# A change to a kernel

A Trainium2 kernel in Tile. Each change is traced through the code before it is run; then its result is given, and at the end why.

## The inputs

From the reference program:

~~~python
D_MODEL = 1024
BATCH = 1
SEQ = 512
DEPTH = 1
HEAD_DIM = 128
DN_HEADS = D_MODEL // 256
DN_WIDTH = DN_HEADS * HEAD_DIM
CONV_WIDTH = 4
CHUNK = 64
SWA_GROUPS = ((128, 1), (512, 4), (2048, 16))
N_GROUPS = 3
SWA_HEADS = D_MODEL // 256
SWA_WIDTH = SWA_HEADS * HEAD_DIM
ROPE_DIM = HEAD_DIM // 4
ROPE_THETA = 500000.0
N_BRANCHES = 2
EPS = 1e-6
NEG_INF = -1e30
IN_SIZES = (3 * DN_WIDTH, DN_WIDTH, DN_HEADS, DN_HEADS,
            N_GROUPS * SWA_WIDTH, N_GROUPS * SWA_WIDTH, N_GROUPS * SWA_WIDTH, SWA_WIDTH,
            N_BRANCHES * D_MODEL)
IN_COLS = sum(IN_SIZES)
DEPTH_2 = 2
N_MEM = 256
GRID_W = 64
Q_BLOCK = 128
NEG_INF_2 = -1e30
D_FF = 2816
MLA_HEADS = 8
MLA_Q_LORA = 256
MLA_KV_LORA = 128
MLA_NOPE = 64
MLA_ROPE = 32
MLA_QK = MLA_NOPE + MLA_ROPE
MLA_V = 64
ROPE_THETA_2 = 10000.0
SWA_HEADS_2 = 4
SWA_KV_HEADS = 2
SWA_GROUP = SWA_HEADS_2 // SWA_KV_HEADS
SWA_DH = 64
SWA_WINDOW = 128
NA_HEADS = 4
NA_DH = 64
NA_KR = 8
NA_KC = 16
MEM_HEADS = 4
def setup_inputs(seed=0):
    out = dict(first_inputs(seed))
    for name, value in second_inputs(seed + 1).items():
        if name != "x":
            out[name + "_2"] = value
    return out
def setup_inputs(seed=0):
    import zlib
    import numpy as np
    out = dict(_drawn_inputs(seed))
    spreads = {}
    factors = {'norm_w': 3.901,
     'dn_dt_bias': 8.0,
     'dn_norm_w': 5.719,
     'q_norm_w': 8.0,
     'k_norm_w': 8.0,
     'ffn1_norm_2': 4.515,
     'mla_q_norm_2': 6.844,
     'mla_kv_norm_2': 3.129,
     'mla_q_gain_2': 6.515,
     'mla_k_gain_2': 6.236,
     'swa_q_gain_2': 8.0,
     'swa_k_gain_2': 8.0,
     'swa_sink_2': 6.525,
     'na_q_gain_2': 8.0,
     'na_k_gain_2': 8.0,
     'mem_norm_x_2': 8.0,
     'mem_norm_m_2': 8.0,
     'mem_q_gain_2': 8.0,
     'mem_k_gain_2': 8.0,
     'ffn2_norm_2': 7.004}
    for name, (base, spread) in spreads.items():
        noise = np.random.default_rng([zlib.crc32(name.encode()), seed]).standard_normal(out[name].shape)
        drawn = base * np.exp(spread * noise) if base else spread * noise
        out[name] = __import__('jax').numpy.asarray(drawn.astype(out[name].dtype))
    for name, factor in factors.items():
        out[name] = (out[name] * factor).astype(out[name].dtype)
    return out
~~~

## The kernel

This version passes the check below. Parts that the changes do not touch are left out, as marked.

~~~python
from contextlib import ExitStack
import numpy as np
import concourse.bass as bass
import concourse.tile as tile
from concourse import mybir
F32 = mybir.dt.float32
F32R = mybir.dt.float32r
BF16 = mybir.dt.bfloat16
AF = mybir.ActivationFunctionType
OP = mybir.AluOpType
AX = mybir.AxisListType
T = 512
D = 1024
KD = D // 128
L2 = 2
FF = 2816
NFF = FF // 128
HFF = NFF // 2
EPS = 1e-6
NEG = -1e30
CH = 2176
def _cols(v, n):
    return np.ascontiguousarray(v.reshape(n, 128).T)
def _ktile(w):
    k, c = w.shape
    return np.ascontiguousarray(w.reshape(k // 128, 128, c).transpose(1, 0, 2)).reshape(128, -1)
def _chunks(w, width):
    return np.stack([_ktile(w[:, i:i + width]) for i in range(0, w.shape[1], width)])
class Packer:
    def __init__(self):
        self.parts, self.at, self.n = [], {}, 0
    def add(self, name, a):
        a = np.asarray(a, np.float32).reshape(128, -1)
        self.at[name] = (self.n, a.shape[1])
        self.parts.append(a)
        self.n += a.shape[1]
    def array(self):
        return np.ascontiguousarray(np.concatenate(self.parts, axis=1))
def _rows(v):
    v = np.asarray(v, np.float32).reshape(1, -1)
    return np.broadcast_to(v, (128, v.shape[1]))
def _rope_tables(theta):
    inv = np.float32(1) / (np.float32(theta) ** (np.arange(0, 32, 2, dtype=np.float32) / np.float32(32)))
    if theta == 500000.0:
        inv = np.float32(theta) ** (-np.arange(0, 32, 2, dtype=np.float32) / np.float32(32))
    ang = np.arange(T, dtype=np.float32)[:, None] * inv[None, :]
    return np.cos(ang).astype(np.float32), np.sin(ang).astype(np.float32)
def _masks_first():
    l = np.arange(128)[:, None]
# ... lines 50 to 52 left out
    for delta in (3, 2, 1, 0, -1, -2, -3):
# ... lines 54 to 57 left out
        else:
            ok = (df >= 1) & (df <= 32)
        parts.append(ok)
    parts.append(df >= 0)
    parts.append((df >= 0) & (df % 4 == 0))
    return np.where(np.stack(parts, 1), np.float32(0), np.float32(NEG)).reshape(128, -1)
def _masks_inverse():
    a = np.arange(128)
    same = (a[:, None] // 64) == (a[None, :] // 64)
    parts = [np.where(same & (a[:, None] <= a[None, :]), 0.0, NEG)]
    for b in (1, 2, 4, 8, 16, 32):
        m = ((a[:, None] // (2 * b)) == (a[None, :] // (2 * b))) & (a[:, None] // b > a[None, :] // b)
        parts.append(np.where(m, -1.0, 0.0))
        if b == 1:
            parts.append(np.where(m.T, -1.0, 0.0))
    return np.stack(parts, 1).reshape(128, 1024)
MASKS = {"maskT": 0, "M1": 1, "M1T": 2, "M2": 3, "M4": 4, "M8": 5, "M16": 6, "M32": 7}
def _bias_swa():
    q = np.arange(128)[:, None, None]
    h = np.arange(4)[None, :, None]
    k = np.arange(384)[None, None, :] - 128
    dist = np.abs(q - k)
    slope = (2.0 ** (-2.0 * (h + 1))).astype(np.float32)
    return np.where(dist <= 128, -slope * dist.astype(np.float32), np.float32(NEG)).astype(np.float32).reshape(128, -1)
# ... lines 82 to 95 left out
def prep(I):
    I = {k: np.asarray(v) for k, v in I.items()}
    A = {}
# ... lines 99 to 105 left out
    for l in range(L2):
# ... lines 107 to 110 left out
        for n, d in (("mla", 64), ("swa", 64), ("na", 64), ("mem", 64)):
            for s in "qk":
                g = I[f"{n}_{s}_gain_2"][l]
                if n == "mla":
# ... lines 115 to 126 left out
    p.add("alog", _rows(np.tile(I["dn_a_log"][0], 4)))
    p.add("dt", _rows(np.tile(I["dn_dt_bias"][0], 4)))
# ... lines 129 to 135 left out
    A["cb"] = _masks_inverse()
    p.add("mask", _masks_first())
    c, s = _rope_tables(500000.0)
    cc = np.concatenate([c, c], 1).reshape(128, 4, 32)
    ss = np.concatenate([-s, s], 1).reshape(128, 4, 32)
    p.add("cos", cc)
    p.add("sin", ss)
    A["c1"] = p.array()
    P1 = p
    p = Packer()
    p.add("swab", _bias_swa())
    c, s = _rope_tables(10000.0)
    p.add("cos", np.concatenate([c, c], 1).reshape(4, 128, 32).transpose(1, 0, 2))
    p.add("sin", np.concatenate([-s, s], 1).reshape(4, 128, 32).transpose(1, 0, 2))
    A["c2"] = p.array()
    P2 = p
    w = I["w_in"][0]
    ba = np.zeros((D, 128), np.float32)
    ba[:, :8] = w[:, 2048:2056]
    A["w_ba"] = _ktile(ba)
    A["w_qkv"] = _chunks(w[:, :1536], 256)
    A["w_dnz"] = _chunks(w[:, 1536:2048], 256)
    o = 2056
    sw = w[:, o:o + 4608].reshape(D, 3, 3, 4, 128).transpose(0, 3, 1, 2, 4).reshape(D, 4608)
    A["w_swa"] = _chunks(sw, 256)
    o += 4608
    A["w_swz"] = _chunks(w[:, o:o + 512], 256)
    o += 512
    A["w_gate"] = _chunks(w[:, o:o + 2048], 256)
    A["w_bdn"] = _chunks(I["w_branch_dn"][0], 512)
    A["w_bsw"] = _chunks(I["w_branch_swa"][0], 512)
    A["w_out"] = _chunks(I["w_out"][0], 256)
    for l in range(L2):
        for n in ("ffn1", "ffn2"):
            w = I[f"{n}_w_in_2"][l]
            w = np.concatenate([w[:, :FF].reshape(D, NFF, 128), w[:, FF:].reshape(D, NFF, 128)], axis=2).reshape(D, -1)
            A[f"{n}_a{l}"] = _chunks(w, 256)
            w = I[f"{n}_w_out_2"][l]
            A[f"{n}_b{l}"] = np.concatenate([_chunks(w[:FF // 2], 128), _chunks(w[FF // 2:], 128)])
        w = I["w_mix_in_2"][l]
        A[f"mixq{l}"] = _ktile(w[:, :256])
        A[f"mixkv{l}"] = _ktile(w[:, 256:384])
        sq = w[:, 416:672].reshape(D, 4, 64)[:, [0, 2, 1, 3]].reshape(D, 256)
        za = np.concatenate([w[:, 384:416], sq, w[:, 672:928]], axis=1)
        A[f"mixA{l}"] = _chunks(za, 272)
        A[f"mixN{l}"] = _chunks(w[:, 928:], 256)
        w = I["mla_w_uq_2"][l]
        A[f"uq{l}"] = np.stack([_ktile(w[:, :384]), _ktile(w[:, 384:])])
        A[f"ukv{l}"] = I["mla_w_ukv_2"][l].reshape(128, 2, 4, 2, 64).transpose(1, 0, 3, 2, 4).reshape(2, 128, 512)
        w = I["w_mix_out_2"][l]
        A[f"mixo_mla{l}"] = _chunks(w[:512], 256)
        A[f"mixo_swa{l}"] = _chunks(w[512:768], 512)
        A[f"mixo_na{l}"] = _chunks(w[768:], 512)
        A[f"memq{l}"] = _chunks(I["mem_w_q_2"][l], 256)
        A[f"memkv{l}"] = _chunks(I["mem_w_kv_2"][l], 256)
        A[f"memo{l}"] = _ktile(I["mem_w_o_2"][l])
        A[f"nab{l}"] = _bias_na(I["na_rel_bias_2"][l])
    A = {k: np.ascontiguousarray(v, np.float32) for k, v in A.items()}
    return A, (P0.at, P1.at, P2.at)
class Prog:
    def __init__(self, ctx, tc, A, at, O):
        self.tc, self.nc, self.A, self.at, self.O = tc, tc.nc, A, at, O
        P = lambda n, b, **k: ctx.enter_context(tc.tile_pool(name=n, bufs=b, **k))
# ... lines 199 to 207 left out
        PS = bass.MemoryType.PSUM
        self.q_acc = P("acc", 3, space=PS)
        self.q_s = P("ss", 2, space=PS)
        self.q_t = P("st", 3, space=PS)
        self.due, self.clock, self.bg = [], 0, []
        self.room(768, raw=3, k=1, p=3, pt=2)
    def room(self, width, **pools):
        if self.scope:
            self.scope.close()
        self.scope = self.ctx.enter_context(ExitStack())
        self.width = width
        for name, bufs in pools.items():
            setattr(self, f"p_{name}", self.scope.enter_context(self.tc.tile_pool(name=f"{name}{width}", bufs=bufs)))
    def start(self):
        self.cst = self.const("cst", self.at[0])
        self.ident = self.c("ident")
        self.ones = self.c("ones")
        self.half = self.p_c.tile([128, 1], F32, name="half")
        self.nc.vector.memset(self.half, -0.5)
    def later(self, n, fn, *a):
        self.due.append((self.clock + n, len(self.due), fn, a))
    def tick(self, steps=1):
        self.clock += 1
        while True:
            run = [d for d in self.due if d[0] <= self.clock]
            if not run:
                break
            d = min(run, key=lambda d: d[0])
            self.due.remove(d)
            d[2](*d[3])
        for _ in range(steps):
            self.step()
    def step(self):
        while self.bg:
            try:
                next(self.bg[0])
                return True
            except StopIteration:
                self.bg.pop(0)
        return False
    def flush(self):
        while self.due:
            self.tick(0)
        while self.step():
            pass
    def const(self, name, at, pool=None):
        n = self.A[name].shape[1]
        t = (pool or self.p_c).tile([128, n], F32, name=name, tag=name)
        self.nc.sync.dma_start(t, self.A[name])
        return t, at
    def c(self, name, src=None):
        t, at = src or self.cst
        o, n = at[name]
        return t[:, o:o + n]
    def b(self, dt=F32):
        return self.p_b.tile([128, 512], dt, name="b", tag="b")
    def p(self):
        return self.p_p.tile([128, self.width], F32, name="p", tag="p")
    def pt(self, dt=F32):
        return self.p_pt.tile([128, self.width], dt, name="pt", tag="pt")
    def x4(self, dt=F32R):
        return self.p_x.tile([128, 4, 512], dt, name="x", tag="x")
    def h(self, dt=F32):
        return self.p_h.tile([128, 4, 512], dt, name="h", tag="h")
    def acc(self):
        return self.q_acc.tile([128, 512], F32, name="acc", tag="acc")
    def ss(self):
        return self.q_s.tile([128, 512], F32, name="ss", tag="ss")
    def st(self):
        return self.q_t.tile([128, 512], F32, name="st", tag="st")
    def small(self, n=32):
        assert n <= 32
        return self.p_s.tile([128, 32], F32, name="s", tag="s", bufs=17)[:, :n]
    def chunk3(self, ap, k, parts=1, low=None):
        nc = self.nc
        low = low or nc.vector
        c = ap.shape[1] // k
        per = k if k * c <= CH // 2 else -(-k // 2)
        hi, lo = [], []
        for k0 in range(0, k, per):
            m = min(per, k - k0) * c
            h = self.p_w.tile([128, CH // 2], F32R, name="wh", tag="wh")
            l = self.p_w.tile([128, CH // 2], F32R, name="wl", tag="wl")
            r = self.p_raw.tile([128, CH // 2], F32, name="raw", tag="raw")
            nc.sync.dma_start(r[:, :m], ap[:, k0 * c:k0 * c + m])
            for i in range(parts):
                s = slice(i * m // parts, (i + 1) * m // parts)
                nc.scalar.activation(h[:, s], r[:, s], AF.Copy)
                low.tensor_tensor(l[:, s], r[:, s], h[:, s].bitcast(F32), op=OP.subtract)
            hi += [h[:, o:o + c] for o in range(0, m, c)]
            lo += [l[:, o:o + c] for o in range(0, m, c)]
        return hi, lo
    def split(self, src, hi, lo, scale=None):
        nc = self.nc
        if scale is None:
            nc.scalar.activation(hi, src, AF.Copy)
            nc.vector.tensor_tensor(lo, src, hi.bitcast(F32), op=OP.subtract)
        else:
            nc.scalar.activation(hi, src, AF.Copy, scale=scale)
            nc.vector.scalar_tensor_tensor(lo, src, scale, hi.bitcast(F32), op0=OP.mult, op1=OP.subtract)
    def gemm_f(self, ps, wh, wl, c0, c1, x, first=True, last=True):
        mm = self.nc.tensor.matmul
        n = len(x)
        for k, (xh, xl) in enumerate(x):
            a, b = wh[k][:, c0:c1], wl[k][:, c0:c1]
            mm(ps, a, xh, start=first and k == 0, stop=False)
            mm(ps, a, xl, start=False, stop=False)
            mm(ps, b, xh, start=False, stop=last and k == n - 1)
    def gemm_f2(self, pa, pb, wh, wl, c0, x, late=1):
        mm = self.nc.tensor.matmul
        n = len(x)
        for ks in (range(n - late), range(n - late, n)):
            for ps, c in ((pa, c0), (pb, c0 + 128)):
                for k in ks:
                    a, b = wh[k][:, c:c + 128], wl[k][:, c:c + 128]
                    mm(ps, a, x[k][0], start=k == 0, stop=False, skip_group_check=True)
                    mm(ps, a, x[k][1], start=False, stop=False, skip_group_check=True)
                    mm(ps, b, x[k][0], start=False, stop=k == n - 1, skip_group_check=True)
    def gemm_t(self, ps, x, sel, wh, wl, c0, c1, ks=None):
        mm = self.nc.tensor.matmul
        n = len(x)
        part = dict(skip_group_check=True) if ks else {}
        for k in ks or range(n):
            a, b = sel(x[k][0]), sel(x[k][1])
            mm(ps, a, wh[k][:, c0:c1], start=k == 0, stop=False, **part)
            mm(ps, a, wl[k][:, c0:c1], start=False, stop=False, **part)
            mm(ps, b, wh[k][:, c0:c1], start=False, stop=k == n - 1, **part)
    def turn(self, ps, src, n=4):
        for i in range(n):
            self.nc.tensor.transpose(ps[:, i * 128:(i + 1) * 128], src(i), self.ident)
    def rsqrt(self, out, ms, scale, eps=EPS):
        n = ms.shape[1]
        self.nc.vector.tensor_scalar(out, ms, scale, eps, op0=OP.mult, op1=OP.add)
        self.nc.gpsimd.tensor_tensor(out, out, self.half.to_broadcast([128, n]), op=OP.pow)
    def norm_split(self, xt, gain, out=None, n=T, parts_first=False):
        return Norm(self, xt, gain, out, n, parts_first)
    def col_sums(self, acc, sels):
        ps = self.st()
        for i, s in enumerate(sels):
            self.nc.tensor.matmul(ps[:, i:i + 1], s(acc), self.ones[:, 0:1], start=True, stop=True)
        return ps[:, :len(sels)]
    def row_ps(self, cols):
        ps = self.ss()
        for i in range(4):
            self.nc.tensor.matmul(ps[:, i * 128:(i + 1) * 128], cols[:, i:i + 1].to_broadcast([128, 128]),
                                  self.ident, start=True, stop=True)
        return ps
    def row(self, cols, R=None):
        ps = self.row_ps(cols)
        if R is None:
            R = self.p_r.tile([128, 512], F32, name="R", tag="R")
        self.nc.scalar.activation(R, ps, AF.Copy)
        return R
    def piped(self, items, lag=2):
        n = len(items)
        for i in range(n + lag + 1):
            for stage, j in ((1, i - lag), (0, i), (2, i - lag - 1)):
                if 0 <= j < n:
                    items[j][stage]()
            yield
    def pipe(self, items, lag=2, steps=1):
        for _ in self.piped(items, lag):
            self.tick(steps)
class Norm:
    def __init__(self, g, xt, gain, out=None, n=T, parts_first=False):
        self.g, self.acc, self.parts, self.n = g, None, [], n
        for k in range(KD):
# ... lines 375 to 377 left out
            g.split(xt(k), xh, xl, gain[:, k:k + 1])
            self.parts.append((xh, xl))
            if not parts_first:
                self.acc = self.add(self.acc, xt(k), None)
# ... lines 382 to 384 left out
        self._rc = self._R = None
    def add(self, acc, x, scale, engine=None):
        g, nc = self.g, self.g.nc
        sq = g.b()[:, :self.n]
        if scale is None:
            nc.scalar.activation(sq, x, AF.Square)
        else:
            nc.scalar.activation(sq, x, AF.Square, scale=scale)
        if acc is None:
            return sq
        (engine or nc.gpsimd).tensor_tensor(acc, acc, sq, op=OP.add)
        return acc
    def cols(self, extra=()):
        if self._rc is None:
            g = self.g
            sels = [nat(i) for i in range(self.n // 128)] + list(extra)
            self._rc = g.p_s.tile([128, 8], F32, name="rc", tag="rc", bufs=3)[:, :len(sels)]
            g.rsqrt(self._rc, g.col_sums(self.acc, sels), 1.0 / D)
        return self._rc
    def row(self):
        if self._R is None:
            self._R = self.g.row(self.cols())
        return self._R
def nat(i):
    return lambda t: t[:, i * 128:(i + 1) * 128]
def mod4(r):
    return lambda t: t[:, r:T:4]
def by_col(t):
    return t.rearrange("p (r c) -> p c r", r=8)
def bc(col, n):
    return col[:, :, None].to_broadcast([128, col.shape[1], n])
def tview(xt):
    return lambda k: xt[k // 4][:, k % 4]
def hs(h):
    return slice(h * 128, (h + 1) * 128)
def v3(t):
    return t.rearrange("p (h i) -> p h i", h=4)
def first_block(g):
    nc, A = g.nc, g.A
    xt = [g.h(), g.h()]
    X = tview(xt)
# ... lines 426 to 434 left out
    C = lambda n: g.c(n, c1)
    cb = g.p_k.tile([128, 8, 128], BF16, name="cb", tag="cb")
# ... lines 437 to 440 left out
    CB = lambda n: cb[:, MASKS[n]][:, None].to_broadcast([128, 4, 128])
    identb = g.p_k.tile([128, 128], BF16, name="identb", tag="identb")
# ... lines 443 to 445 left out
    col = g.p_s.tile([128, 12, 16], F32, name="col", bufs=1)
# ... lines 447 to 450 left out
    def rates():
        rc = norm.cols([mod4(i) for i in range(4)])
        R = norm.row()
        ba = g.b()
        nc.vector.tensor_tensor(ba[:8], psba[:8], R[:8], op=OP.mult)
        g.later(1, rates2, ba)
    def rates2(ba):
        ps = g.st()
# ... lines 459 to 472 left out
    def decays():
        ps = g.st()
        nc.tensor.matmul(ps[:, 0:16], C("tri"), cv(GG), start=True, stop=True)
        nc.tensor.matmul(ps[:, 16:32], C("suf"), cv(GG), start=True, stop=True)
        nc.scalar.activation(col[:, EGC:EGC + 2].rearrange("p a b -> p (a b)"), ps[:, :32], AF.Exp)
        nc.vector.tensor_tensor(cv(FK), cv(EGC), cv(BETA), op=OP.mult)
# ... lines 479 to 508 left out
    S = {}
    egl = g.p_s.tile([128, 4, 2, 4], F32, name="egl", bufs=1)
# ... lines 511 to 530 left out
    def values():
        S["vb"] = g.h()
        for p in range(4):
            ps = g.st()
            g.turn(ps, lambda h: qkv[2][:, h, hs(p)])
            nc.vector.tensor_tensor(v3(S["vb"][:, p]), v3(ps), bc(cp(BETA, p), 128), op=OP.mult)
            yield
    def decay(p):
        G = g.b()
        nc.gpsimd.tensor_tensor(v3(G), C("tri")[:, None].to_broadcast([128, 4, 128]), bc(cp(GG, p), 128), op=OP.mult)
        return G
    def between(p):
        G = decay(p)
        yield
        ps = g.ss()
        nc.tensor.matmul(ps, C("suf"), G, start=True, stop=False)
        nc.tensor.matmul(v3(ps), identb, CB("maskT"), start=False, stop=True)
        dts[p] = g.b()
        nc.scalar.activation(dts[p], ps, AF.Exp)
    def gram(name, p, rhs):
        if name not in S:
            S[name] = g.h()
        ps = g.ss()
        for h in range(4):
            nc.tensor.matmul(ps[:, hs(h)], qkv[1][:, h, hs(p)], rhs[:, h, hs(p)], start=True, stop=True)
        nc.vector.tensor_tensor(S[name][:, p], ps, dts[p], op=OP.mult)
    def key_grams():
        for p in range(4):
            yield from between(p)
            yield
            gram("N", p, S["kb"])
        S.pop("kb")
    def query_grams():
        S["qe"] = g.h()
        G = decay(0)
        for p in range(4):
# ... lines 567 to 572 left out
            if p < 3:
                G = decay(p + 1)
# ... lines 575 to 591 left out
    rc, R = norm.cols(), norm.row()
# ... lines 593 to 597 left out
    for p in range(4):
        N = N4[:, p]
        Ts[p], Us[p] = T4[:, p], g.b()
        ps = g.st()
# ... lines 602 to 607 left out
    def part(t, b, i):
        return t.rearrange("p (h n two b) -> p h n two b", h=4, two=2, b=b)[:, :, :, i]
    def packed(ps, b):
        return ps[:, :256].rearrange("p (h n b) -> p h n b", h=4, b=b)
    def inv_mm(ps, lhsT, rhs):
        for h in range(4):
            nc.tensor.matmul(ps[:, h], lhsT[:, hs(h)], rhs[:, h], start=True, stop=True)
    def inv_x(p, b):
        ps = packed(g.ss(), b)
        inv_mm(ps, N4[:, p], part(Ts[p], b, 0))
        m = cb[:, MASKS[f"M{b}"]].rearrange("p (n two b) -> p n two b", two=2, b=b)[:, :, 0]
        nc.vector.tensor_tensor(part(Xs[p], b, 0), ps, m[:, None].to_broadcast([128, 4, 64 // b, b]), op=OP.mult)
    def inv_tu(p, b):
        X = Xs.pop(p)
# ... lines 622 to 648 left out
    for _ in inverse():
        g.tick()
    g.flush()
    qkv.clear()
    nw4 = g.h()
    for p in range(4):
        ps = g.ss()
        for h in range(4):
            nc.tensor.matmul(ps[:, hs(h)], S["kbg"][:, p, hs(h)], Us[p][:, hs(h)], start=True, stop=True)
        nc.scalar.activation(nw4[:, p], ps, AF.Copy, scale=-1.0)
    S.pop("kbg")
    z4, dnT = g.h(), g.h()
    dng = C("dng")
    def scan():
        St = None
        for p in range(4):
            U = Us.pop(p)
# ... lines 666 to 670 left out
            for c in range(2):
# ... lines 672 to 675 left out
                if not first:
                    for h in range(4):
                        nc.tensor.matmul(psv[r, hs(h)], nw4[:, p, hc(h)], St[:, hs(h)], start=False, stop=True, skip_group_check=True)
                nc.scalar.activation(vn[r], psv[r], AF.Copy)
                if not last:
                    Sn = g.p()[:, :512]
# ... lines 682 to 699 left out
            sq = g.b()
            nc.scalar.activation(sq, pso, AF.Square)
            ms, f = g.small(8), g.small(4)
            rq = cp(RQ, p)
            nc.vector.reduce_sum(ms[:, 0:4], v3(sq), axis=AX.X)
            nc.vector.tensor_tensor(ms[:, 4:8], rq, rq, op=OP.mult)
            nc.vector.tensor_tensor(ms[:, 0:4], ms[:, 0:4], ms[:, 4:8], op=OP.mult)
            g.rsqrt(f, ms[:, 0:4], 1.0 / 128)
            nc.vector.tensor_tensor(f, f, rq, op=OP.mult)
            o = g.b()
            nc.vector.tensor_tensor(v3(o), v3(pso), bc(f, 128), op=OP.mult)
            nc.gpsimd.tensor_tensor(o, o, z4[:, p], op=OP.mult)
            g.later(4, finish, p, o)
    def finish(p, o):
        ps = g.st()
        g.turn(ps, lambda h: o[:, hs(h)])
        dst = dnT.rearrange("p h (r l) -> p h r l", r=4)[:, :, :, p * 32:p * 32 + 32]
        nc.scalar.activation(dst, ps.rearrange("p (h l r) -> p h r l", h=4, r=4), AF.Copy)
    for half in range(2):
        wh, wl = g.chunk3(A["w_dnz"][half], 8)
        for p in range(4):
            ps = g.acc()
            g.gemm_t(ps[:, :256], x, nat(p), wh, wl, 0, 256)
            z = z4[:, p, half * 256:half * 256 + 256]
            nc.scalar.activation(z, ps[:, :256], AF.Silu, scale=rc[:, p:p + 1])
            zv = z.rearrange("p (h d) -> p h d", h=2)
            nc.gpsimd.tensor_tensor(zv, zv, dng[:, None].to_broadcast([128, 2, 128]), op=OP.mult)
            if half == 0 and p == 0:
                g.bg.append(scan())
            g.tick()
    zs4 = g.h()
    xm, xm4 = [g.b() for k in range(4)], None
    for half in range(2):
        wh, wl = g.chunk3(A["w_swz"][half], 8)
        if half == 0:
            xm4 = g.h()
            for k in range(KD):
                xm.append(xm4[:, k - 4]) if k >= 4 else None
                nc.sync.dma_start(xm[k], A["xm"][k])
        for j in range(2):
# ... lines 740 to 743 left out
            nc.scalar.activation(z, z, AF.Silu)
            g.tick(2)
    gn = g.c("norm_w")
    for k in range(KD):
        g.split(xm[k], *x[k], gn[:, k:k + 1])
    R = g.row(rc[:, 4:8])
    swT = g.h()
    def attn_first(hd, q4, k4, v4):
        sc = 128 ** -0.5
        mask = C("mask")
        pso = g.ss()
        for r in range(4):
            s0, s1 = g.ss(), g.ss()
            nc.tensor.matmul(s0, q4[:, 0, hs(r)], k4[:, 0], start=True, stop=True)
            for i in (1, 2):
                nc.tensor.matmul(s1[:, hs(i - 1)], q4[:, i, hs(r)], k4[:, i, hs(r)], start=True, stop=True)
            P = g.p()
            m = g.small(6)
            nc.vector.tensor_tensor_reduce(P[:, :512], s0, mask[:, (3 - r) * 128:(7 - r) * 128], -sc, 3e38, OP.add, OP.min, m[:, 0:1])
            nc.vector.tensor_tensor_reduce(P[:, 512:], s1[:, :256], mask[:, 896:1152], -sc, m[:, 0:1], OP.add, OP.min, m[:, 1:2])
            nc.scalar.activation(P, P, AF.Exp, scale=-1.0, bias=m[:, 1:2], accum_out=m[:, 2:3])
            nc.vector.reciprocal(m[:, 3:4], m[:, 2:3])
            nc.vector.tensor_scalar(P, P, m[:, 3:4], None, op0=OP.mult)
            yield
            t0, t1 = g.st(), g.st()
            PT = g.pt()
            g.turn(t0, lambda i: P[:, hs(i)])
            g.turn(t1, lambda i: P[:, hs(4 + i)], 2)
            nc.scalar.activation(PT[:, :512], t0, AF.Copy)
            nc.vector.tensor_copy(PT[:, 512:], t1[:, :256])
            yield
            for i in range(6):
                v = v4[:, i, 0:128] if i < 4 else v4[:, r, hs(i - 3)]
                nc.tensor.matmul(pso[:, hs(r)], v, PT[:, hs(i)], start=i == 0, stop=i == 5)
        by_r = lambda t: t.rearrange("p (r l) -> p r l", r=4)
        nc.vector.tensor_tensor(by_r(swT[:, hd]), by_r(pso), zs4[:, hd].rearrange("p (l r) -> p r l", r=4), op=OP.mult)
        yield
    gain = {0: C("qg").rearrange("p (g d) -> p g d", g=3), 1: C("kg").rearrange("p (g d) -> p g d", g=3)}
    cos, sin = C("cos").rearrange("p (r d) -> p r d", r=4), C("sin").rearrange("p (r d) -> p r d", r=4)
    heads = {}
    def prepare(ys, blocks, qk):
        n = len(qk)
        ms, f = g.small(4 * n), g.small(4 * n)
        y4 = lambda t: t.rearrange("p (r b d) -> p r b d", r=2, b=2)
        for i in range(2):
            y = y4(ys[i])[:, :, qk[0]:qk[-1] + 1]
            sv = y4(g.b())[:, :, :n]
            nc.scalar.activation(sv, y, AF.Square)
            nc.vector.reduce_sum(ms[:, i * 2 * n:(i + 1) * 2 * n].rearrange("p (r b) -> p r b", r=2), sv, axis=AX.X)
        g.rsqrt(f, ms, 1.0 / 128)
        for r in range(4):
            for jj, j in enumerate(qk):
                i = blocks[j][1]
                y = y4(ys[r // 2])[:, r % 2, j]
                nc.vector.scalar_tensor_tensor(y, y, f[:, r * n + jj:r * n + jj + 1], gain[i // 3][:, i % 3], op0=OP.mult, op1=OP.mult)
        for i in range(2):
            y = y4(ys[i])[:, :, qk[0]:qk[-1] + 1]
            co = cos[:, 2 * i:2 * i + 2, None].to_broadcast([128, 2, n, 32])
            si = sin[:, 2 * i:2 * i + 2, None].to_broadcast([128, 2, n, 32])
            tv = g.b()[:, :64 * n].rearrange("p (r b d) -> p r b d", r=2, b=n)
            nc.gpsimd.tensor_tensor(tv[..., 0:16], y[..., 16:32], si[..., 0:16], op=OP.mult)
            nc.gpsimd.tensor_tensor(tv[..., 16:32], y[..., 0:16], si[..., 16:32], op=OP.mult)
            nc.gpsimd.tensor_tensor(y[..., 0:32], y[..., 0:32], co, op=OP.mult)
            nc.gpsimd.tensor_tensor(y[..., 0:32], y[..., 0:32], tv, op=OP.add)
    def place(ys, blocks, qk):
        for j in qk:
            hd, i = blocks[j]
            ps = g.st()
            g.turn(ps, lambda r: ys[r // 2].rearrange("p (r b d) -> p r b d", r=2, b=2)[:, r % 2, j])
            nc.scalar.activation(heads[hd][i // 3][:, i % 3], ps, AF.Copy)
    for ci in range(18):
        wh, wl = g.chunk3(A["w_swa"][ci], 8)
        blocks = [divmod(2 * ci + j, 9) for j in range(2)]
        for hd, i in blocks:
            if i == 0:
                heads[hd] = (g.h(), g.h(), g.h())
        qk = [j for j in range(2) if blocks[j][1] < 6]
        ys = [g.b(), g.b()] if qk else []
        for r in range(4):
            ps = g.acc()
            g.gemm_t(ps[:, :256], x, nat(r), wh, wl, 0, 256)
            if qk:
                c = slice(qk[0] * 128, qk[-1] * 128 + 128)
                y = ys[r // 2].rearrange("p (r n) -> p r n", r=2)[:, r % 2]
                nc.scalar.activation(y[:, c], ps[:, c], AF.Copy, scale=rc[:, 4 + r:5 + r])
            for j, (hd, i) in enumerate(blocks):
                if i >= 6:
                    nc.scalar.activation(heads[hd][2][:, r, hs(i - 6)], ps[:, hs(j)], AF.Copy, scale=rc[:, 4 + r:5 + r])
            g.tick()
        if qk:
            prepare(ys, blocks, qk)
            g.later(4, place, ys, blocks, qk)
        for hd, i in blocks:
            if i == 8:
                g.bg.append(attn_first(hd, *heads[hd]))
    parts = {}
    def branch(i, src):
        hi, lo = g.h(F32R), g.h(F32R)
        for k in range(4):
            g.split(src[:, k], hi[:, k], lo[:, k])
        parts[i] = [(hi[:, k], lo[:, k]) for k in range(4)]
    sig = []
    for m in range(8):
        wh, wl = g.chunk3(A["w_gate"][m], 8)
        for j in range(2):
            ps = g.acc()
            g.gemm_f(ps, wh, wl, j * 128, j * 128 + 128, x)
            k = 2 * m + j
            if k % 4 == 0:
                sig.append(g.h())
            s = sig[k // 4][:, k % 4]
            nc.vector.tensor_tensor(s, ps, R, op=OP.mult)
            nc.scalar.activation(s, s, AF.Sigmoid)
            if k == 9:
                branch(0, dnT)
            if k == 13:
                branch(1, swT)
            g.tick(2)
    g.flush()
    merged = []
    for half in range(2):
        wd = g.chunk3(A["w_bdn"][half], 4)
        ws = g.chunk3(A["w_bsw"][half], 4)
        for j in range(4):
# ... lines 868 to 878 left out
            g.split(a, mh, ml)
            merged.append((mh, ml))
    xt = [g.h(), g.h()]
    X = tview(xt)
# ... lines 883 to 885 left out
        wh, wl = g.chunk3(A["w_out"][m], 8)
        pa, pb = g.acc(), g.acc()
        g.gemm_f2(pa, pb, wh, wl, 0, merged, 2 if m == 0 else 1)
        for j, ps in enumerate((pa, pb)):
# ... lines 890 to 892 left out
def ffn(g, name, l, xt, x, row, done=None):
    nc, A = g.nc, g.A
    X = tview(xt)
    wa, wb = A[f"{name}_a{l}"], A[f"{name}_b{l}"]
    for half in range(2):
        hh, hl = [g.h(F32R) for _ in range(3)], [g.h(F32R) for _ in range(3)]
        hv = [(hh[f // 4][:, f % 4], hl[f // 4][:, f % 4]) for f in range(HFF)]
        for f in range(HFF):
# ... lines 901 to 904 left out
            R = row()
# ... lines 906 to 910 left out
            g.split(t, *hv[f])
            g.tick()
        for d in range(KD):
            wh, wl = g.chunk3(wb[half * KD + d], HFF)
            cuts = (0, 256, T) if done and half and d == KD - 1 else (0, T)
            for c in map(slice, cuts, cuts[1:]):
# ... lines 917 to 919 left out
                if done and half:
                    done(d, c)
            g.tick()
class Attn:
    def __init__(self, g, nh, d, qT, kT, v, o, window=None, bias=None, sink=None, done=None, by_head=False, per=1):
        self.g, self.nh, self.d, self.qT, self.kT, self.v, self.o = g, nh, d, qT, kT, v, o
        self.window, self.bias, self.sink, self.done, self.by_head = window, bias, sink, done, by_head
        self.st, self.per, self.step = {}, per, nh // per
    def items(self):
        order = [(h, i) for h in range(self.nh) for i in range(4)] if self.by_head else [(i, h) for i in range(4) for h in range(self.nh // self.per)]
        return [tuple((lambda f, a=a, b=b: (lambda: f(a, b)))(f) for f in (self.scores, self.turn, self.values)) for a, b in order]
    def tile_head(self, a, b):
        return (b, a) if self.by_head else (a, b)
    def scores(self, a, b):
# ... lines 934 to 938 left out
        if b == 0:
            self.st[a] = g.small(32)
            self.bt = self.bias(i) if self.bias else None
        m, w, per = self.st[a], n * 128, self.per
        s = g.ss()[:, :per * w]
        for j in range(per):
            sj = s[:, j * w:(j + 1) * w]
            q, k = self.qT(h + j * self.step, i), self.kT(h + j * self.step)
# ... lines 947 to 953 left out
        P = g.p()
        mx, l = (m[:, o + b:o + b + (per - 1) * self.step + 1:self.step] for o in (0, n_in))
        if self.bt:
            nc.vector.tensor_tensor_reduce(P[:, :w], s, self.bt(h, lo, hi), -1.0,
                                           self.sink[:, h:h + 1] if self.sink is not None else 3e38, OP.add, OP.min, mx)
            nc.scalar.activation(P[:, :w], P[:, :w], AF.Exp, scale=-1.0, bias=mx, accum_out=l)
        else:
            nc.vector.tensor_reduce(mx, s.rearrange("p (j k) -> p j k", j=per) if per > 1 else s, axis=AX.X, op=OP.max, negate=True)
            for j in range(per):
                c = slice(j * w, (j + 1) * w)
                nc.scalar.activation(P[:, c], s[:, c], AF.Exp, bias=mx[:, j:j + 1], accum_out=l[:, j:j + 1])
        self.st[a, b] = P
    def turn(self, a, b):
        g, nc = self.g, self.g.nc
        i, h = self.tile_head(a, b)
        lo, hi = self.window(i)
        n = (hi - lo) * self.per
        P = self.st.pop((a, b))
        t = g.st()
        g.turn(t, lambda k: P[:, hs(k)], n)
        PT = g.pt()
        if self.per > 1:
            nc.vector.tensor_copy(PT[:, :n * 128], t[:, :n * 128])
        else:
            nc.scalar.activation(PT[:, :n * 128], t[:, :n * 128], AF.Copy)
        self.st[a, b] = PT
    def values(self, a, b):
# ... lines 981 to 984 left out
        PT = self.st.pop((a, b))
# ... lines 986 to 1007 left out
class Latent:
    def __init__(self, g, q, k, v):
        self.g, self.q, self.k, self.v, self.st = g, q, k, v, {}
        self.acc, self.o = None, None
    def items(self):
        return [tuple((lambda f=f, h=h, n=n: f(h, n)) for f in (self.scores, self.turn, self.values)) for h in range(8) for n in range(4)]
    def scores(self, h, i):
        g, nc = self.g, self.g.nc
        if (h % 2, i) == (0, 0):
            self.st["m", h // 2] = g.small(16)
        m, n = self.st["m", h // 2], 2 * i + h % 2
        mx, l = m[:, n:n + 1], m[:, 8 + n:9 + n]
        s = g.ss()
        nc.tensor.matmul(v3(s), self.q[h // 4][:96, i, hs(h % 4)], self.k[h // 4][:96, :, hs(h % 4)], start=True, stop=True)
        P = g.p()
        nc.vector.tensor_reduce(mx, s, axis=AX.X, op=OP.max, negate=True)
        self.last = nc.scalar.activation(P, s, AF.Exp, bias=mx, accum_out=l)
        self.st[h, i] = P
    def turn(self, h, n):
        g, nc = self.g, self.g.nc
        i, b = n - n % 2, n % 2
        t = g.st()
        for k in range(2):
            for j in range(2):
                nc.tensor.transpose(t[:, hs(2 * k + j)], self.st[h, i + j][:, hs(2 * b + k)], g.ident)
        hi, lo = g.pt(F32R), g.pt(F32R)
        g.split(t, hi, lo)
        self.st["t", h, n] = hi, lo
    def values(self, h, n):
# ... lines 1037 to 1040 left out
        ps = self.ps[:, i * 256:i * 256 + 256]
        P = self.st.pop(("t", h, n))
# ... lines 1043 to 1068 left out
    def out(self, gain):
        g, nc = self.g, self.g.nc
        rc = g.small(4)
        g.rsqrt(rc, g.col_sums(self.acc, [nat(i) for i in range(4)]), 1.0 / 512)
        ps = g.row_ps(rc)
        hi, lo, parts = g.h(F32R), g.h(F32R), []
        for k in range(4):
            o = self.o[:, k]
            nc.vector.tensor_tensor(o, o, ps, op=OP.mult)
            parts.append((hi[:, k], lo[:, k]))
            g.split(o, *parts[-1], gain[:, k:k + 1])
        return parts
def near(i):
    return max(i - 1, 0), min(i + 2, 4)
def head_norm(g, z, nh, d):
    nc = g.nc
    sq = g.b()[:, :nh * d]
    zv, sv = z.rearrange("p (h d) -> p h d", h=nh), sq.rearrange("p (h d) -> p h d", h=nh)
    m = g.small(2 * nh)
    nc.scalar.activation(sq, z, AF.Square)
    nc.vector.reduce_sum(m[:, :nh], sv, axis=AX.X)
    g.rsqrt(m[:, nh:2 * nh], m[:, :nh], 1.0 / d)
    nc.vector.tensor_tensor(zv, zv, bc(m[:, nh:2 * nh], d), op=OP.mult)
def gain_col(g, name, l, scale):
    t = g.small(1)
    g.nc.vector.scalar_tensor_tensor(t, g.c(f"{name}qg{l}"), scale, g.c(f"{name}kg{l}"), op0=OP.mult, op1=OP.mult)
    return t
def rope_tables(g, c2, l, s, tab):
    gain = g.c(f"mla{s}r{l}")
    nc = g.nc
    cos = g.c("cos", c2).rearrange("p (i d) -> p i d", i=4)
    sin = g.c("sin", c2).rearrange("p (i d) -> p i d", i=4)
    nc.gpsimd.tensor_tensor(tab[:, 0], cos, gain[:, None].to_broadcast([128, 4, 32]), op=OP.mult)
    nc.gpsimd.tensor_tensor(tab[:, 1, :, 0:16], sin[:, :, 0:16], gain[:, None, 16:32].to_broadcast([128, 4, 16]), op=OP.mult)
    nc.gpsimd.tensor_tensor(tab[:, 1, :, 16:32], sin[:, :, 16:32], gain[:, None, 0:16].to_broadcast([128, 4, 16]), op=OP.mult)
    return tab
def rope(g, y, tab, i, nh):
    nc = g.nc
    tv = g.b()[:, :nh * 32].rearrange("p (h d) -> p h d", h=nh)
    co = tab[:, 0, i:i + 1].to_broadcast([128, nh, 32])
    nc.gpsimd.tensor_tensor(tv[..., 0:16], y[..., 16:32], tab[:, 1, i:i + 1, 0:16].to_broadcast([128, nh, 16]), op=OP.mult)
    nc.gpsimd.tensor_tensor(tv[..., 16:32], y[..., 0:16], tab[:, 1, i:i + 1, 16:32].to_broadcast([128, nh, 16]), op=OP.mult)
    nc.gpsimd.tensor_tensor(y, y, co, op=OP.mult)
    nc.gpsimd.tensor_tensor(y, y, tv, op=OP.add)
class MemKV:
    def __init__(self, g, l):
        nc, A = g.nc, g.A
# ... lines 1116 to 1118 left out
        def X(k):
            if k % 2 == 0:
                self.raw = g.b()
                nc.sync.dma_start(self.raw, A["mem"][:, k * 256:(k + 2) * 256])
            return self.raw[:, (k % 2) * 256:(k % 2) * 256 + 256]
# ... lines 1124 to 1127 left out
    def project(self, kv):
        g, nc, z = self.g, self.g.nc, self.v if kv else self.k
        wh, wl = g.chunk3(g.A[f"memkv{self.l}"][kv], 8)
        for i in range(2):
            ps = g.acc()
            g.gemm_t(ps[:, :256], self.norm.parts, nat(i), wh, wl, 0, 256)
            nc.scalar.activation(z[:, i * 256:(i + 1) * 256], ps[:, :256], AF.Copy, scale=self.norm.cols()[:, i:i + 1])
            g.tick()
        if kv == 0:
            head_norm(g, z, 8, 64)
            g.later(4, self.turn)
    def turn(self):
        g = self.g
        ps = g.st()
        g.turn(ps, lambda n: self.k[:, (n % 2) * 256 + (n // 2) * 128:(n % 2) * 256 + (n // 2) * 128 + 128])
        self.kT = g.b(F32R), g.b(F32R)
        g.split(ps, *self.kT)
def mixer(g, l, xt, c2):
    nc, A = g.nc, g.A
    X = tview(xt)
# ... lines 1148 to 1153 left out
    def latent(k, ps, gain):
        sq = g.b()
        nc.scalar.activation(sq, ps, AF.Square)
        g.split(ps, chi[:, k], clo[:, k], gain)
        sqs.append(sq)
    wh, wl = g.chunk3(A[f"mixq{l}"], 8)
# ... lines 1160 to 1165 left out
    wh, wl = g.chunk3(A[f"mixkv{l}"], 8)
    ps = g.acc()
    g.gemm_f(ps, wh, wl, 0, 128, x)
    latent(2, ps, g.c(f"mlakv{l}"))
    rc = g.p_s.tile([128, 8], F32, name="rc", tag="rc", bufs=3)
    ps = g.st()
# ... lines 1172 to 1174 left out
    fc = g.p_s.tile([128, 8], F32, name="fc", tag="fc", bufs=1)
    def latent_norms():
        ps = g.st()
# ... lines 1178 to 1189 left out
    kr = g.p_s.tile([128, 4, 32], F32, name="kr", tag="kr", bufs=1)
# ... lines 1191 to 1193 left out
        wh, wl = nw
# ... lines 1195 to 1208 left out
    def turned(z, c, hi, lo, gain=None):
        ps = g.st()
        g.turn(ps, lambda i: z[:, i, hs(c)])
        g.split(ps, hi, lo, gain)
# ... lines 1213 to 1219 left out
    def group(name, o, i, k0):
        m, sq = g.small(2), g.b()
        nc.scalar.activation(sq[:, :256], o[:, i, :256], AF.Square, accum_out=m[:, 0:1])
        g.rsqrt(m[:, 1:2], m[:, 0:1], 1.0 / 256)
        nc.vector.tensor_scalar(o[:, i, :256], o[:, i, :256], m[:, 1:2], None, op0=OP.mult)
        if name == "na":
            turns.append((name, o, i, k0))
        else:
            g.later(3, group_turn, name, o, i, k0)
    def group_turn(name, o, i, k0):
        if name not in parts:
            t = g.h(F32R) if name == "na" else g.p_k.tile([128, 4, 512], F32R, name="og", tag="og")
            parts[name] = [(t[:, k], t[:, 2 + k]) for k in range(2)]
        ps = g.st()
# ... lines 1234 to 1246 left out
    def swa_bias(j):
        return lambda h, lo, hi: swab[:, h, (lo - j + 1) * 128:(hi - j + 1) * 128]
# ... lines 1249 to 1252 left out
    tabs = g.p_k.tile([128, 2, 2, 4, 32], F32, name="tabs", tag="tabs")
# ... lines 1254 to 1257 left out
    def na_tile(c, j, y):
        ps = g.st()
        g.turn(ps, lambda i: y[:, hs(i)])
        k = 2 * c + j
        dst = zn[:, :, hs(k)] if c < 2 else znv[:, :, hs(j)]
        nc.vector.tensor_tensor(dst, v3(ps), bc(rc[:, 4:8], 128), op=OP.mult)
        if k == 3:
            for i in range(4):
                head_norm(g, zn[:, i], 8, 64)
# ... lines 1267 to 1269 left out
    def vpart(i, hh):
        return zs[:, i, 256:] if hh else znv[:, i, 256:]
    def split_values(hh):
        mv[hh] = g.h(F32R)
        for i in range(4):
            z = mv[hh][:, i].rearrange("p (a b d) -> p a b d", a=2, b=4)
            v = vpart(i, hh).rearrange("p (a b d) -> p a b d", a=2, b=2)
            nc.scalar.activation(z[:, :, 0::3], v, AF.Copy)
            nc.gpsimd.tensor_tensor(z[:, :, 1:3], v, z[:, :, 0::3].bitcast(F32), op=OP.subtract)
    def heads_out(y, dst, i, q):
        ps = g.st()
        for h in range(4):
            nc.tensor.transpose(ps[:96, hs(h)], y[:, h * 96:(h + 1) * 96], g.ident)
        if q:
            nc.scalar.activation(dst[:96, i], ps[:96], AF.Copy, scale=qcol[:96])
        else:
            nc.vector.tensor_copy(dst[:96, i], ps[:96])
    h4 = lambda t: t.rearrange("p (h d) -> p h d", h=4)
    kk = g.p_s.tile([128, 4, 32], F32, name="kk", tag="kk", bufs=1)
    ks = g.small(4)
    uw = {}
    def queries(hh, i):
        if i == 0:
            mq[hh] = g.x4(F32) if hh else g.h()
            uw["q"] = g.chunk3(A[f"uq{l}"][hh], 2)
        wq, q = uw["q"], mq[hh]
        y = g.b()[:, :384]
        ps = g.acc()
        g.gemm_t(ps[:, :384], cq, nat(i), *wq, 0, 384)
        nc.scalar.activation(y, ps[:, :384], AF.Copy, scale=fc[:, i:i + 1])
        head_norm(g, y, 4, 96)
        rope(g, h4(y)[:, :, 64:], tq, i, 4)
        g.later(3, heads_out, y, q, i, True)
# ... lines 1303 to 1312 left out
        ps = g.acc()
# ... lines 1314 to 1317 left out
        ps = g.acc()
# ... lines 1319 to 1328 left out
    def mla_prep(items):
        for f, hh, i in items:
            f(hh, i)
            yield
    g.bg.append(mla_prep([(queries, 0, i) for i in range(4)]))
    for c in range(3):
        wh, wl = nw
# ... lines 1336 to 1346 left out
    def out_proj(name):
        w, x = A[f"mixo_{name}{l}"], parts[name]
        n = 8 // len(x)
        for m in range(KD // n):
            wh, wl = g.chunk3(w[m], len(x))
            for j in range(n):
                ps, d = g.ss(), n * m + j
                g.gemm_f(ps, wh, wl, j * 128, j * 128 + 128, x)
                nc.vector.tensor_tensor(X(d), X(d), ps, op=OP.add)
                yield
    def na_bias(j):
        lo, hi = near(j)
        t = [g.b()[:, :384] for h in range(4)]
        for h in range(4):
            nc.sync.dma_start(t[h][:, :(hi - lo) * 128], A[f"nab{l}"][j][:, h, (lo - j + 1) * 128:(hi - j + 1) * 128])
        return lambda h, lo, hi: t[h][:, :(hi - lo) * 128]
    g.bg.append(mla_prep([(f, hh, i) for f, hh in ((keys, 0), (queries, 1), (keys, 1)) for i in range(4)]))
# ... lines 1364 to 1378 left out
    def rest():
        yield
        split_values(1)
        for n, t in enumerate(turns):
            g.later(1 + n, group_turn, *t)
        for _ in range(20):
            yield
        yield from out_proj("na")
# ... lines 1387 to 1401 left out
def memory(g, l, xt, mem):
    nc, A = g.nc, g.A
    X = tview(xt)
    norm = g.norm_split(X, g.c(f"mem_norm_x{l}"))
    wh, wl = g.chunk3(A[f"memq{l}"][0], 8)
    qT = g.h(F32R)
    gq = gain_col(g, "mem", l, 0.125)
    def place(i, z):
        ps = g.st()
        g.turn(ps, lambda hp: z[:, hs(hp)], 2)
        g.split(ps[:, :256].rearrange("p (k t) -> p k t", k=2), qT[:, :2, hs(i)], qT[:, 2:, hs(i)], gq)
    def query(i, ps):
        z = g.b()[:, :256]
        nc.scalar.activation(z, ps[:, :256], AF.Copy, scale=norm.cols()[:, i:i + 1])
        head_norm(g, z, 4, 64)
        g.later(2, place, i, z)
# ... lines 1418 to 1428 left out
    def turned(i):
        ps = g.st()
        g.turn(ps, lambda c: o[:, i, hs(c)], 2)
        kv = ps[:, :256].rearrange("p (k t) -> p k t", k=2)
        g.split(kv, hi[:, 0:2, hs(i)], lo[:, 0:2, hs(i)])
        if i == 1:
            g.bg.append(out(0))
    def out(hf):
        if not w:
            w["o"] = g.chunk3(A[f"memo{l}"], 2)
        c = slice(hf * 256, hf * 256 + 256)
        parts = [(hi[:, k, c], lo[:, k, c]) for k in range(2)]
        for k in range(KD):
            ps = g.acc()[:, :256]
            g.gemm_f(ps, *w["o"], k * 128, k * 128 + 128, parts)
            nc.vector.tensor_tensor(X(k)[:, c], X(k)[:, c], ps, op=OP.add)
            yield
# ... lines 1446 to 1449 left out
    ps = g.ss()
# ... lines 1451 to 1457 left out
def last_norm(g, xt, gain):
    nc = g.nc
    X = tview(xt)
# ... lines 1461 to 1473 left out
        ps, rc = g.st(), g.small(2)
# ... lines 1475 to 1478 left out
        ps, R = g.ss()[:, c], g.b()[:, c]
# ... lines 1480 to 1488 left out
def second_block(g, xt):
    nc = g.nc
    X = tview(xt)
# ... lines 1492 to 1495 left out
    for l in range(L2):
# ... lines 1497 to 1502 left out
        if l + 1 < L2:
            gg = g.p_s.tile([128, 8], F32, name="gg", tag="gg", bufs=1)
# ... lines 1505 to 1523 left out
def body(tc, A, at, O):
    with ExitStack() as ctx:
        g = Prog(ctx, tc, A, at, O)
        second_block(g, first_block(g))
def kernel(**inputs):
# ... lines 1529 to 1533 left out
    A = {k[3:]: nc.dram_tensor(k, v.shape, mybir.dt.from_np(v.dtype), kind="ExternalInput").ap() for k, v in arrays.items()}
    O = {"out": nc.dram_tensor("out_0", (KD, 128, T), F32, kind="ExternalOutput").ap()}
# ... lines 1536 to 1541 left out
~~~

## The check

Each version is built for the chip and then run in the instruction-level simulator with its race detector on. The run must end, and the outputs must be finite and agree with the reference within bounds. A version can fail by a data race, a semaphore race, a deadlock, NaN or inf, wrong values, a read of memory that it has not written, or a refusal by the build. The simulator fills memory that was never written with NaN and refuses most reads of bytes that still belong to an earlier tile. Tile gives a tile its slot at its first write; tiles of one tag take their slots in the order in which the code first writes them, while other ready work may be reordered; a deadlock over slots is found when the kernel is built.

## Change 1, to the kernel above

~~~diff
--- before.py
+++ after.py
@@ -157,7 +157,7 @@
     A["w_dnz"] = _chunks(w[:, 1536:2048], 256)
     o = 2056
     sw = w[:, o:o + 4608].reshape(D, 3, 3, 4, 128).transpose(0, 3, 1, 2, 4).reshape(D, 4608)
-    A["w_swa"] = _chunks(sw, 256)
+    A["w_swa"] = _chunks(sw, 512)
     o += 4608
     A["w_swz"] = _chunks(w[:, o:o + 512], 256)
     o += 512
@@ -282,7 +282,7 @@
         nc = self.nc
         low = low or nc.vector
         c = ap.shape[1] // k
-        per = k if k * c <= CH // 2 else -(-k // 2)
+        per = -(-k // -(-2 * k * c // CH))
         hi, lo = [], []
         for k0 in range(0, k, per):
             m = min(per, k - k0) * c
@@ -781,26 +781,25 @@
     gain = {0: C("qg").rearrange("p (g d) -> p g d", g=3), 1: C("kg").rearrange("p (g d) -> p g d", g=3)}
     cos, sin = C("cos").rearrange("p (r d) -> p r d", r=4), C("sin").rearrange("p (r d) -> p r d", r=4)
     heads = {}
+    y4 = lambda t: t.rearrange("p (b d) -> p b d", b=4)
     def prepare(ys, blocks, qk):
         n = len(qk)
         ms, f = g.small(4 * n), g.small(4 * n)
-        y4 = lambda t: t.rearrange("p (r b d) -> p r b d", r=2, b=2)
-        for i in range(2):
-            y = y4(ys[i])[:, :, qk[0]:qk[-1] + 1]
-            sv = y4(g.b())[:, :, :n]
-            nc.scalar.activation(sv, y, AF.Square)
-            nc.vector.reduce_sum(ms[:, i * 2 * n:(i + 1) * 2 * n].rearrange("p (r b) -> p r b", r=2), sv, axis=AX.X)
+        for r in range(4):
+            sv = y4(g.b())[:, :n]
+            nc.scalar.activation(sv, y4(ys[r])[:, qk[0]:qk[-1] + 1], AF.Square)
+            nc.vector.reduce_sum(ms[:, r * n:(r + 1) * n], sv, axis=AX.X)
         g.rsqrt(f, ms, 1.0 / 128)
         for r in range(4):
             for jj, j in enumerate(qk):
                 i = blocks[j][1]
-                y = y4(ys[r // 2])[:, r % 2, j]
+                y = y4(ys[r])[:, j]
                 nc.vector.scalar_tensor_tensor(y, y, f[:, r * n + jj:r * n + jj + 1], gain[i // 3][:, i % 3], op0=OP.mult, op1=OP.mult)
-        for i in range(2):
-            y = y4(ys[i])[:, :, qk[0]:qk[-1] + 1]
-            co = cos[:, 2 * i:2 * i + 2, None].to_broadcast([128, 2, n, 32])
-            si = sin[:, 2 * i:2 * i + 2, None].to_broadcast([128, 2, n, 32])
-            tv = g.b()[:, :64 * n].rearrange("p (r b d) -> p r b d", r=2, b=n)
+        for r in range(4):
+            y = y4(ys[r])[:, qk[0]:qk[-1] + 1]
+            co = cos[:, r:r + 1].to_broadcast([128, n, 32])
+            si = sin[:, r:r + 1].to_broadcast([128, n, 32])
+            tv = g.b()[:, :32 * n].rearrange("p (b d) -> p b d", b=n)
             nc.gpsimd.tensor_tensor(tv[..., 0:16], y[..., 16:32], si[..., 0:16], op=OP.mult)
             nc.gpsimd.tensor_tensor(tv[..., 16:32], y[..., 0:16], si[..., 16:32], op=OP.mult)
             nc.gpsimd.tensor_tensor(y[..., 0:32], y[..., 0:32], co, op=OP.mult)
@@ -809,33 +808,33 @@
         for j in qk:
             hd, i = blocks[j]
             ps = g.st()
-            g.turn(ps, lambda r: ys[r // 2].rearrange("p (r b d) -> p r b d", r=2, b=2)[:, r % 2, j])
+            g.turn(ps, lambda r: y4(ys[r])[:, j])
             nc.scalar.activation(heads[hd][i // 3][:, i % 3], ps, AF.Copy)
-    for ci in range(18):
+    for ci in range(9):
         wh, wl = g.chunk3(A["w_swa"][ci], 8)
-        blocks = [divmod(2 * ci + j, 9) for j in range(2)]
+        blocks = [divmod(4 * ci + j, 9) for j in range(4)]
         for hd, i in blocks:
             if i == 0:
                 heads[hd] = (g.h(), g.h(), g.h())
-        qk = [j for j in range(2) if blocks[j][1] < 6]
-        ys = [g.b(), g.b()] if qk else []
+        qk = [j for j in range(4) if blocks[j][1] < 6]
+        ys = [g.b() for r in range(4)] if qk else []
         for r in range(4):
             ps = g.acc()
-            g.gemm_t(ps[:, :256], x, nat(r), wh, wl, 0, 256)
+            g.gemm_t(ps, x, nat(r), wh, wl, 0, 512)
             if qk:
                 c = slice(qk[0] * 128, qk[-1] * 128 + 128)
-                y = ys[r // 2].rearrange("p (r n) -> p r n", r=2)[:, r % 2]
-                nc.scalar.activation(y[:, c], ps[:, c], AF.Copy, scale=rc[:, 4 + r:5 + r])
+                nc.scalar.activation(ys[r][:, c], ps[:, c], AF.Copy, scale=rc[:, 4 + r:5 + r])
             for j, (hd, i) in enumerate(blocks):
                 if i >= 6:
                     nc.scalar.activation(heads[hd][2][:, r, hs(i - 6)], ps[:, hs(j)], AF.Copy, scale=rc[:, 4 + r:5 + r])
-            g.tick()
+            g.tick(2 if r < 3 else 3)
         if qk:
             prepare(ys, blocks, qk)
-            g.later(4, place, ys, blocks, qk)
+            g.later(2, place, ys, blocks, qk)
         for hd, i in blocks:
             if i == 8:
-                g.bg.append(attn_first(hd, *heads[hd]))
+                start = lambda hd=hd: g.bg.append(attn_first(hd, *heads[hd]))
+                g.later(2, start) if (hd, 5) in blocks else start()
     parts = {}
     def branch(i, src):
         hi, lo = g.h(F32R), g.h(F32R)
~~~

### Trace

1. Hunks in order.
- `prep`: `A["w_swa"]` becomes 4608/512 = 9 chunks of [128, 4096].
- `chunk3`: a new `per` formula, which sets the count of `wh`, `wl` and `raw` tiles and the columns used in each, for every caller.
- `prepare`: `y4` is hoisted and three-dimensional; `ys` are four `b` tiles, one per `r`; `ms`/`f`, `cos`/`sin` and `tv` are indexed per `r`.
- `place`: reads `y4(ys[r])[:, j]`.
- Loop: 9 trips, four blocks each, `acc` used 512 wide, ticks of 2, 2, 2, 3 steps, `place` delayed 2 ticks, and an optional delayed start of `attn_first`.

2. `per = -(-k // -(-2 * k * c // CH))`. The inner part is ceil(2kc/2176) = ceil(kc/1088); `per` is ceil(k over that). k=8, c=256: 2 parts, per 4, 1024 columns. k=8, c=272: 2176/1088 = 2, per 4, exactly 1088. k=11, c=128: 2 parts, per 6, 768. k=4, c=512: per 2. k=2, c=1024: per 1, 1024. k=2, c=384 or k=4, c=256: one part. All equal the old values. The new case k=8, c=512 gives 4 parts, per 2, 1024 columns, inside the 1088-column tile. `hi` receives 2×4 = 8 slices, as `gemm_t` indexes.

3. Do four live `wh` tiles fit the tag? All four are needed from r=0 to r=3, so fewer than four slots would deadlock. The count for `p_w` is left out. The merge builds `wd` and `ws` with k=4, c=512, two pieces each, before its `for j in range(4)` loop. The readers there are left out, but two weight sets built ahead of one loop point to four slots already needed. `raw` has 3 slots, and each is freed after its own split, which needs no later piece. The next trip's first `wh` waits for r=3 matmuls emitted earlier. No cycle appears in the printed lines.

4. PSUM: `gemm_t(ps, x, nat(r), wh, wl, 0, 512)` writes 512 fp32 = 2048 bytes. The Trainium skill's PSUM page limits one matmul output to one 2 KiB bank, and this fills exactly one. Each `r` has one group in its own tile, opened by `start=k == 0` and closed at k=7, so no second group's start clears its bits.

5. Block lists (i values, head changes): ci=0: 0–3; ci=1: 4–7; ci=2: 8 of head 0, then 0–2 of head 1; ci=3: 3–6; ci=4: 7, 8, then 0, 1 of head 2; ci=5: 2–5; ci=6: 6, 7, 8, then 0 of head 3; ci=7: 1–4; ci=8: 5–8. `qk` is [0..3], [0,1], [1,2,3], [0,1,2], [2,3], [0..3], [3], [0..3], [0]: always contiguous. The ACT copy writes exactly columns `qk[0]*128` to `qk[-1]*128+128`, and `prepare` and `place` read only those, so unwritten parts of `ys` are never read.

6. `prepare` arithmetic: `ms` is `small(4*n)`, at most 16 columns. `reduce_sum(ms[:, r * n:(r + 1) * n], sv)` takes [128, n, 128] to [128, n]; `f[:, r*n+jj]` matches that layout, as the old (2i+r')·n+jj did. `cos[:, r:r+1]` is [128, 1, 32] broadcast to [128, n, 32], the shape used by `rope`. `tv` needs 32·n ≤ 128 columns, and both its halves are written before the last add reads it. GpSimd sees only SBUF operands.

7. Is q or k complete before `attn_first` is emitted? `place` runs at the second tick of the next chunk. Head 0: (0,5) in ci=1, placed at ci=2 r=1, start after ci=2. Head 1: ci=3, placed in ci=4, start after ci=4. Head 2: ci=5, placed in ci=6, start after ci=6. Head 3 has (3,5) in ci=8 itself, so its start goes through `later(2, start)`. Both entries are due at one clock; `place` is appended first, and `min` over the list returns the first tie. `lambda hd=hd` binds the head. The order holds.

8. Is `swT` complete before `branch(1, swT)` at k=13? `attn_first` takes 9 steps to its last yield. Head 2 gets 2+2+2+3 = 9 in ci=7. Head 3 starts in the tick of k=1, whose two steps follow the due work; five ticks finish it in k=5. The write is emitted well before k=13.

9. `h` slots. In ci=3 r=0 the v tile of head 1 (block i=6) is written before any step of head 0's attention; q is placed at r=1. Live: `dnT`, `zs4`, three of head 0, v and q = 7. `swT` joins at the end of that attention, in ci=3 r=3, making 8; head 1's k follows in ci=4. The passing gate loop needs `sig` 4, `parts` 4 and `swT` = 9 at k=13, all read later. So 8 fits.

10. An earlier question for the same pool: head 0's v is first written at ci=1 r=0, after 16 + 9 background steps, where the old code had 16 + 12. `scan` is partly left out, so its step count is unknown. Any remaining scan work is ahead in the FIFO and independent of the head tiles; it is a possible squeeze, not a shown fault.

11. `b` slots. Emission order is four `ys(ci)`, short-lived `sv` and `tv`, `ys(ci+1)[0]` and `[1]`, then `place(ci)`, then `ys(ci+1)[2]`. So six are live at most, against four before; the third new `ys` waits only for transposes already emitted. The `p_b` count is left out. The four `Us`, the four `xm` tiles and scan's `sq` and `o` show a pool used well beyond four, though no printed line proves six exactly.

12. Other tags: in `attn_first`, `pso` gets its `ss` slot only at its first values matmul, after `s0` and `s1` were read, and attentions run one after another in FIFO. `st` has 3: `t0`, `t1` and `place`'s tile. `P` and `PT` use is unchanged.

13. Weighing: no printed line reads early, overruns or mixes values. The riskiest new access is head 3's q/k read in `attn_first`, closed by the `later(2, start)` line behind `place`. The residual risk is a slot deadlock on `b` or `wh`, whose counts are unseen. The forecast is a pass.

Verdict before the run: it passes the check (chance of passing: 83 in 100).

### Result

The version passed the check. It also gave the right result on a Trainium2 chip.

## Why change 1 passed

A near version read memory that it had not written, or went out of bounds:

~~~text
RuntimeError: Attempt to read data for sbuf tensor h_3560 (id: 418) accessed memory that's potentially conflicting with
  - h_2523 (line 271, 
~~~

From that version to this one:

~~~diff
--- before.py
+++ after.py
@@ -834,5 +834,6 @@
         for hd, i in blocks:
             if i == 8:
-                g.bg.append(attn_first(hd, *heads[hd]))
+                start = lambda hd=hd: g.bg.append(attn_first(hd, *heads[hd]))
+                g.later(2, start) if (hd, 5) in blocks else start()
     parts = {}
     def branch(i, src):
~~~

The last of the nine trips, ci=8, holds (3,5), (3,6), (3,7) and (3,8). It produces the last k block of head 3 and also triggers its attention. `place` fills `heads[3][1][:, 2]` only at the second tick after the trip, because of `g.later(2, place, ys, blocks, qk)`.

`attn_first` reads that plane in its first step: `s1` uses `k4[:, i, hs(r)]` with i=2. In the near version the generator was appended at once. Head 2 had used up its nine steps in ci=7, so head 3's first step ran in the tick of k=0, one tick before `place`. The read was therefore emitted before the write.

The message names h_3560, likely head 3's k tile, conflicting with h_2523, likely the earlier owner of the slot. Planes 0 and 1 were placed by then; plane 2 was not.

Here `(hd, 5) in blocks` is true for head 3 only, and `start` goes through `later(2, start)`. Both entries fall due at one clock. `min(run, key=lambda d: d[0])` returns the first of a tie, and `place` was appended first. `tick` runs its due work before its steps, so the write is emitted before the read. Heads 0, 1 and 2 get block 5 one trip earlier. The rule comes from the code and the message.

The trace in hindsight. The forecast was right. Step 7 decided it: head 3 alone has block 5 in its starting trip, and the tie runs `place` first. Step 8's count of nine steps also holds: the attention runs from k=1 to k=5, before k=13.



Steps 3, 9, 10 and 11 rested on left-out pool counts or on the left-out length of `scan`. The result settles them for this version: four `wh` pieces, six `b` tiles and the `h` tiles do not deadlock. Step 12 covers only r=0: from r=1 on, `pso` already holds one of the two `ss` slots, so `s1` must wait for the read of `s0`; the pass shows this is met.

To carry over. When wider chunks put a deferred write's last block and the start of its reader in the same trip, count the ticks of both for every head, the last trip included, and check which of two entries due at one clock runs first.
